# A change to a kernel

A Trainium2 kernel in Tile. Each change is traced through the code before it is run; then its result is given, and at the end why.

## The inputs

From the reference program:

~~~python
D_MODEL = 1024
BATCH = 1
SEQ = 256
DEPTH = 2
HEAD_DIM = 64
NSA_HEADS = 8
NSA_KV_HEADS = 2
NSA_GROUP = NSA_HEADS // NSA_KV_HEADS
MOBA_HEADS = 8
MIX_WIDTH = (NSA_HEADS + MOBA_HEADS) * HEAD_DIM
ROT_DIM = HEAD_DIM // 4
ROPE_THETA = 500000.0
CMP_LEN = 32
CMP_STRIDE = 16
CMP_HIDDEN = 256
SLC_BLOCK = 64
SLC_TOPN = 16
WINDOW = 512
MOBA_BLOCK = 256
MOBA_TOPK = 3
Q_BLOCK = 128
SLC_CHUNK = 128
MOBA_CHUNK = 32
D_FF = 2816
EPS = 1e-6
NEG = -1e30
FORCE_BONUS = 1e4
NSA_Q_COLS = NSA_HEADS * HEAD_DIM
NSA_KV_COLS = 3 * 2 * NSA_KV_HEADS * HEAD_DIM
NSA_GATE_COLS = NSA_HEADS * 3
MOBA_COLS = 3 * MOBA_HEADS * HEAD_DIM
IN_COLS = NSA_Q_COLS + NSA_KV_COLS + NSA_GATE_COLS + MOBA_COLS
kernel_name = "hymba_nsa_moba_macaron"
_drawn_inputs = setup_inputs
def setup_inputs(seed: int = 0) -> dict:
    key = jax.random.key(seed)
    ks = jax.random.split(key, 19)
    def w(k, shape, fan_in):
        return jax.random.normal(k, shape, jnp.float32) * fan_in ** -0.5
    def gain(k, shape):
        return 1.0 + 0.02 * jax.random.normal(k, shape, jnp.float32)
    return {
        "x": jax.random.normal(ks[0], (BATCH, SEQ, D_MODEL), jnp.float32),
        "norm_ffn1": gain(ks[1], (DEPTH, D_MODEL)),
        "w_ffn1_gate": w(ks[2], (DEPTH, D_MODEL, D_FF), D_MODEL),
        "w_ffn1_up": w(ks[3], (DEPTH, D_MODEL, D_FF), D_MODEL),
        "w_ffn1_down": w(ks[4], (DEPTH, D_FF, D_MODEL), D_FF),
        "norm_mix": gain(ks[5], (DEPTH, D_MODEL)),
        "w_in": w(ks[6], (DEPTH, D_MODEL, IN_COLS), D_MODEL),
        "pos_ck": 0.1 * jax.random.normal(ks[7], (DEPTH, CMP_LEN, HEAD_DIM), jnp.float32),
        "w_ck1": w(ks[8], (DEPTH, CMP_LEN * HEAD_DIM, CMP_HIDDEN), CMP_LEN * HEAD_DIM),
        "w_ck2": w(ks[9], (DEPTH, CMP_HIDDEN, HEAD_DIM), CMP_HIDDEN),
        "pos_cv": 0.1 * jax.random.normal(ks[10], (DEPTH, CMP_LEN, HEAD_DIM), jnp.float32),
        "w_cv1": w(ks[11], (DEPTH, CMP_LEN * HEAD_DIM, CMP_HIDDEN), CMP_LEN * HEAD_DIM),
        "w_cv2": w(ks[12], (DEPTH, CMP_HIDDEN, HEAD_DIM), CMP_HIDDEN),
        "w_out": w(ks[13], (DEPTH, MIX_WIDTH, D_MODEL), MIX_WIDTH),
        "norm_ffn2": gain(ks[14], (DEPTH, D_MODEL)),
        "w_ffn2_gate": w(ks[15], (DEPTH, D_MODEL, D_FF), D_MODEL),
        "w_ffn2_up": w(ks[16], (DEPTH, D_MODEL, D_FF), D_MODEL),
        "w_ffn2_down": w(ks[17], (DEPTH, D_FF, D_MODEL), D_FF),
        "norm_final": gain(ks[18], (D_MODEL,)),
    }
def setup_inputs(seed=0):
    import zlib
    import numpy as np
    out = dict(_drawn_inputs(seed))
    spreads = {}
    factors = {'norm_ffn1': 4.442,
     'norm_mix': 5.672,
     'pos_ck': 8.0,
     'norm_ffn2': 5.092,
     'norm_final': 8.443,
     'pos_cv': 4.621}
    for name, (base, spread) in spreads.items():
        noise = np.random.default_rng([zlib.crc32(name.encode()), seed]).standard_normal(out[name].shape)
        drawn = base * np.exp(spread * noise) if base else spread * noise
        out[name] = __import__('jax').numpy.asarray(drawn.astype(out[name].dtype))
    for name, factor in factors.items():
        out[name] = (out[name] * factor).astype(out[name].dtype)
    return out
~~~

## The kernel

This version passes the check below. Parts that the changes do not touch are left out, as marked.

~~~python
from contextlib import ExitStack
import numpy as np
import concourse.bass as bass
from concourse import mybir
from concourse._compat import with_exitstack
F32 = mybir.dt.float32
BF16 = mybir.dt.bfloat16
F32R = mybir.dt.float32r
I32 = mybir.dt.int32
AF = mybir.ActivationFunctionType
OP = mybir.AluOpType
AX = mybir.AxisListType
D, S, L, DH = 1024, 256, 2, 64
FF = 2816
KT = D // 128
NJ = FF // 128
EPS = 1e-6
TAIL = 4
WARM = 24
LAG = 3
NEG = -1e30
FLOOR = -9e29
ROT = 16
THETA = 500000.0
NC_, CS, CL = 15, 16, 32
GCOL = 280
MOBA0 = 512 + 768 + 24
NORMS = [("norm_ffn1", 0), ("norm_mix", 0), ("norm_ffn2", 0),
         ("norm_ffn1", 1), ("norm_mix", 1), ("norm_ffn2", 1), ("norm_final", None)]
PHASES = [("ffn1", 0), ("mix", 0), ("ffn2", 0), ("ffn1", 1), ("mix", 1), ("ffn2", 1)]
# ... lines 31 to 48 left out
V_SPLIT = [(0, 3), (3, 6), (6, 8)]
def unit_cols(u):
    if u[0] == "v":
        a, b = V_SPLIT[u[3]]
        return (b - a) * GCOL
    return 1024
def all_units(phases):
    return [u for ph, l in phases for u in phase_units(ph, l)]
def pair_cols(base, a, b):
    return [(base + a * DH, base + (a + 1) * DH), (base + b * DH, base + (b + 1) * DH)]
ROWS = [None] * DH
for _d in range(ROT // 2):
    ROWS[8 * _d], ROWS[8 * _d + 4] = _d, _d + ROT // 2
_rest = iter(range(ROT, DH))
ROWS = [next(_rest) if r is None else r for r in ROWS]
def unit_data(u, w):
    kind, what, l, i = u
    if kind in ("gate", "up"):
        a = w[f"w_{what}_{kind}"][l][:, i * 128:(i + 1) * 128]
        return a.reshape(KT, 128, 128).transpose(1, 0, 2)
    if kind == "down":
        return w[f"w_{what}_down"][l][i * 128:(i + 1) * 128]
    if kind == "in":
        if what == "q":
            cols = pair_cols(0, i, 4 + i)
        elif what == "kv":
            cols = [(512 + i * 128, 512 + (i + 1) * 128)]
        else:
            base = MOBA0 + (512 if what == "mk" else 0)
            cols = [(base + i * 128, base + (i + 1) * 128)]
        a = np.concatenate([w["w_in"][l][:, s:e] for s, e in cols], axis=1)
        if what != "kv" or i in (2, 4):
            a = a.reshape(D, 2, DH)[:, :, ROWS].reshape(D, 128)
        return a.reshape(KT, 128, 128).transpose(1, 0, 2)
    if kind == "v":
        a0, b0 = V_SPLIT[i]
        m = w["w_in"][l]
        a = np.concatenate([m[:, 512 + 384:512 + 512], m[:, 512 + 640:512 + 768], m[:, 1280:1304]], axis=1)
        return a.reshape(KT, 128, GCOL)[a0:b0].transpose(1, 0, 2)
    if kind == "mv":
        a = w["w_in"][l][:, MOBA0 + 1024:MOBA0 + 1536]
        return a.reshape(KT, 128, 512)[2 * i:2 * i + 2].transpose(1, 0, 2)
    if kind == "out":
        m = w["w_out"][l]
# ... lines 93 to 96 left out
def constants():
    half = ROT // 2
    inv = np.power(np.float32(THETA), -(np.arange(0, ROT, 2, dtype=np.float32) / np.float32(ROT))).astype(np.float32)
    ang = np.arange(S, dtype=np.float32)[:, None] * inv[None, :]
    cos, sin = np.cos(ang).astype(np.float32), np.sin(ang).astype(np.float32)
    C = np.ones((128, S), np.float32)
    Sg = np.zeros((128, S), np.float32)
    for h in range(2):
        for d in range(half):
            C[h * 64 + 8 * d] = C[h * 64 + 8 * d + 4] = cos[:, d]
            Sg[h * 64 + 8 * d] = -sin[:, d]
# ... lines 108 to 131 left out
CONST = constants()
# ... lines 133 to 136 left out
CONST_COLS = _o
# ... lines 138 to 141 left out
SMALL_COLS = _o
def small_data(w):
    parts = []
    for l in range(L):
        pos = np.stack([w[n][l].reshape(16, 128) for n in ("pos_ck", "pos_cv")])
        parts.append(pos.transpose(2, 0, 1).reshape(128, 32))
        k2 = w["w_ck2"][l][:, ROWS].reshape(2, 128, 1, 64)
        parts.append(np.concatenate([k2, k2], axis=2).transpose(1, 0, 2, 3).reshape(128, 256))
        parts.append(w["w_cv2"][l].reshape(2, 128, 64).transpose(1, 0, 2).reshape(128, 128))
    parts.append(w["x"][0].reshape(2, 128, D).transpose(1, 0, 2).reshape(128, 2 * D))
    return np.ascontiguousarray(np.concatenate(parts, axis=1))
def gain_data(w):
    g = [w[n] if l is None else w[n][l] for n, l in NORMS]
    return np.ascontiguousarray(np.stack([a.reshape(KT, 128) for a in g]).transpose(2, 0, 1).reshape(128, 56))
def compress_data(w):
    a = np.stack([w["w_ck1"], w["w_cv1"]], axis=1).reshape(L, 2, 4, 4, 128, 256)
    return np.ascontiguousarray(a.transpose(0, 2, 4, 1, 3, 5))
class Stream:
    def __init__(self, nc, dram, units, raw_pool, hl_pool, n_raw, n_hl):
        self.nc, self.dram, self.units = nc, dram, units
        self.raw_pool, self.raw_free = raw_pool, n_raw
        self.hl_pool, self.hl_free = hl_pool, n_hl
        self.off, o = [], 0
        for u in units:
            self.off.append(o)
            o += 128 * unit_cols(u)
        self.raw, self.parts, self.waiting = {}, {}, None
        self.at_dma = self.at_split = self.at_use = 0
    def loads(self, n=99):
        while n and self.raw_free and self.at_dma < len(self.units):
            i = self.at_dma
            c = unit_cols(self.units[i])
            t = self.raw_pool.tile([128, 1024], F32, name="wraw")
            for a, b in self.pieces(i):
                src = bass.AP(tensor=self.dram.tensor, offset=self.dram.offset + self.off[i] + a,
                              ap=[[c, 128], [1, b - a]])
                self.last = self.nc.sync.dma_start(t[:, a:b], src).ins
            self.raw[i] = t
            self.raw_free -= 1
            self.at_dma += 1
            n -= 1
    def pieces(self, i):
        c = unit_cols(self.units[i])
        return [(0, c // 2), (c // 2, c)] if i < 2 else [(0, c)]
    def split(self, n=1, reserve=0, pool=False):
        while n and self.at_split < len(self.units) and self.hl_free > reserve:
            i = self.at_split
            self.loads()
            if i not in self.raw:
                self.low()
                self.loads()
            c = unit_cols(self.units[i])
            raw = self.raw.pop(i)
            hi = self.hl_pool.tile([128, 1024], F32R, name="whi")
            lo = self.hl_pool.tile([128, 1024], F32R, name="wlo")
            for a, b in self.pieces(i):
                self.nc.scalar.copy(hi[:, a:b], raw[:, a:b])
            self.low()
            self.waiting = (i, c, raw, hi, lo, self.nc.gpsimd if pool else self.nc.vector)
            self.hl_free -= 1
            self.at_split += 1
            n -= 1
    def low(self):
        if self.waiting:
            i, c, raw, hi, lo, eng = self.waiting
            self.waiting = None
            eng.tensor_sub(lo[:, :c], raw[:, :c], hi[:, :c].bitcast(F32))
            self.parts[i] = (hi, lo)
            self.raw_free += 1
            self.loads()
    def pump(self, n=9, reserve=1, pool=False):
        self.split(n, reserve, pool)
    def use(self, *expect):
        i = self.at_use
        u = self.units[i]
        assert u == expect or u[:1] + u[2:] == expect, (u, expect)
        self.at_use += 1
        while i not in self.parts:
            if self.waiting and self.waiting[0] == i:
                self.low()
                break
            before = self.at_split
            self.split(1)
            assert self.at_split > before, "no room to split a block that is due"
        return i, self.parts[i]
    def done(self, i):
        self.parts.pop(i)
        self.hl_free += 1
@with_exitstack
def trunk(ctx, tc, xin, wst, w1st, gains, glast, cst, small, out, phases=PHASES, n_raw=5, n_hl=7):
    nc = tc.nc
    V, A, G, T = nc.vector, nc.scalar, nc.gpsimd, nc.tensor
    base = ctx.enter_context(tc.tile_pool(name="base", bufs=1))
    rawp = ctx.enter_context(tc.tile_pool(name="raw", bufs=n_raw))
    hlp = ctx.enter_context(tc.tile_pool(name="hl", bufs=n_hl))
    mp = ctx.enter_context(tc.tile_pool(name="mix", bufs=1))
    ps = ctx.enter_context(tc.tile_pool(name="ps", bufs=1, space=bass.MemoryType.PSUM))
    st = Stream(nc, wst, all_units(phases), rawp, hlp, n_raw, n_hl)
    def load_aside(dst, src):
        with tc.issue_after(st.last):
            nc.sync.dma_start(dst, src)
    BUFS = {"A": 4, "B": 2, "C": 1, "D": 1}
    def bank(tag):
        return ps.tile([128, 512], F32, name="ps" + tag, tag="ps" + tag, bufs=BUFS[tag])
    X = base.tile([128, 2, D], F32, name="X")
    XF = mp.tile([128, KT, S], F32, name="XF", tag="KM", bufs=1)
    g_t = base.tile([128, 56], F32, name="g")
    ones = base.tile([128, 1], F32, name="ones")
    warm = base.tile([128, 1], F32, name="warm")
    sm_t = base.tile([128, SMALL_COLS], F32, name="small")
    cs_t = base.tile([128, CONST_COLS], F32, name="const")
    V.memset(ones, 1.0)
    zero = base.tile([128, 256], BF16, name="zero")
    V.memset(zero, 0.0)
    idle = bank("A")
    for _ in range(WARM):
        T.matmul(idle[:, :256], zero[:, :128], zero, start=True, stop=True)
    nc.scalar.dma_start(XF[:, :2], xin[:, :2])
    nc.scalar.dma_start(g_t, gains)
    A.activation(warm, ones, AF.Square)
    st.loads(1)
    for k in range(2, KT, 2):
        nc.sync.dma_start(XF[:, k:k + 2], xin[:, k:k + 2])
    st.loads()
    nc.scalar.dma_start(cs_t[:, :128], cst[:, :128])
    def con(n):
        a, c = CONST_AT[n]
        return cs_t[:, a:a + c]
    def sml(n):
        a, c = SMALL_AT[n]
        return sm_t[:, a:a + c]
    ident = con("ident")
    gcol = g_t.rearrange("p (n k) -> p n k", n=7)
    SW = base.tile([128, 4, S], F32, name="SW")
    KC = base.tile([128, 32], F32, name="KC")
    G.memset(SW, 0.0)
    G.memset(KC, 0.0)
    state = {}
    def x_split(d, ni, eng, src):
        xh, g = state["xh"][:, d], gcol[:, ni, d:d + 1]
        if eng is A:
            A.activation(xh, src, AF.Copy, scale=g)
        else:
            V.tensor_scalar(xh, src, g, None, op0=OP.mult)
        V.scalar_tensor_tensor(state["xl"][:, d], src, g, xh.bitcast(F32), op0=OP.mult, op1=OP.subtract)
    def x_new():
        state["xh"] = base.tile([128, KT, S], F32R, name="xh")
        state["xl"] = base.tile([128, KT, S], F32R, name="xl")
    def half_of(h):
        return slice(h * 512, (h + 1) * 512)
    def x_turn(i, h):
        if h == 0:
            x_new()
        for d0 in (4 * h, 4 * h + 2):
            b = bank("A")
            for d in (d0, d0 + 1):
                for t in range(2):
                    o = (d - d0) * S + t * 128
                    T.transpose(b[:, o:o + 128], X[:, t, d * 128:(d + 1) * 128], ident)
            for d in (d0, d0 + 1):
                x_split(d, i, A, b[:, (d - d0) * S:(d - d0 + 1) * S])
    def x_add(h, o):
        if h == 0:
            state["sq"] = base.tile([128, 2, 2], F32, name="sq", bufs=2)
        for t in range(2):
            V.tensor_add(X[:, t, half_of(h)], X[:, t, half_of(h)], o[t, h])
        for t in range(2):
            q = mp.tile([128, 512], F32, name="sqt", tag="P", bufs=3)
            A.activation(q, X[:, t, half_of(h)], AF.Square, accum_out=state["sq"][:, h, t:t + 1])
    def x_norm():
        sq = state["sq"]
        G.tensor_add(sq[:, 0], sq[:, 0], sq[:, 1])
        state["rs"] = inv_rms(sq[:, 0], G)
    def x_start():
        x_new()
        sq = state["sq"] = mp.tile([128, 2, S], F32, name="sqacc", tag="P", bufs=3)
        for d in range(KT):
            x_split(d, 0, V if d in (1, 3, 6) else A, XF[:, d])
        G.tensor_mul(sq, XF[:, :2], XF[:, :2])
        for d in range(2, KT, 2):
            q = mp.tile([128, 2, S], F32, name="sqt", tag="P", bufs=3)
            if d == 2:
                G.tensor_mul(q, XF[:, d:d + 2], XF[:, d:d + 2])
            else:
                A.activation(q, XF[:, d:d + 2], AF.Square)
            G.tensor_add(sq, sq, q)
    def last_add(t, h, o):
        if (t, h) == (0, 0):
            state["sq"] = base.tile([128, 2, 2], F32, name="sq", bufs=2)
            state["yg"] = mp.tile([128, 2, D], F32, name="yg", tag="mixn", bufs=1)
        x = X[:, t, half_of(h)]
        V.tensor_add(x, x, o[t, h])
        q = mp.tile([128, 512], F32, name="sqt", tag="P", bufs=3)
        A.activation(q, x, AF.Square, accum_out=state["sq"][:, t, h:h + 1])
        V.tensor_mul(state["yg"][:, t, half_of(h)], x, state["gain"][:, half_of(h)])
    def last_norm(t):
        sq, yg = state["sq"], state["yg"]
        V.tensor_add(sq[:, t, :1], sq[:, t, :1], sq[:, t, 1:])
        rs = inv_rms(sq[:, t, :1], V)
        for h in range(2):
            y = yg[:, t, half_of(h)]
            if h:
                V.tensor_scalar(y, y, rs, None, op0=OP.mult)
            else:
                A.activation(y, y, AF.Copy, scale=rs)
            (nc.scalar, nc.sync)[h].dma_start(out[t * 128:(t + 1) * 128, half_of(h)], y)
    INV = -3.0 / 16
    def inv_rms(ss, eng):
        n = ss.shape[-1]
        v = base.tile([128, 2, 2], F32, name="nv", bufs=2)[:, :, :n]
        y = base.tile([128, 2], F32, name="ny", bufs=2)[:, :n]
        t = base.tile([128, 2], F32, name="nt", bufs=2)[:, :n]
        u = base.tile([128, 2], F32, name="nu", bufs=2)[:, :n]
        def plus_times(o, a, c, b, scale):
            if eng is V:
                V.scalar_tensor_tensor(o, a, c, b, op0=OP.add, op1=OP.mult)
            else:
                G.tensor_scalar(u, a, c, scale, op0=OP.add, op1=OP.mult)
                G.tensor_mul(o, u, b)
        eng.tensor_scalar(v[:, 0], ss, 1.0 / D, EPS, op0=OP.mult, op1=OP.add)
        eng.tensor_scalar(y.bitcast(I32), v[:, 0].bitcast(I32), -0.5, float(0x5F3759DF), op0=OP.mult, op1=OP.add)
        eng.tensor_scalar(v[:, 1], v[:, 0], 9.0 / 64, None, op0=OP.mult)
        eng.tensor_mul(t, y, y)
        eng.tensor_mul(t, t, v[:, 0])
        plus_times(t, t, -10.0 / 3, t, 1.0)
        plus_times(y, t, 5.0, y, 1.0)
        eng.tensor_mul(t, y, y)
        eng.tensor_mul(t, t, v[:, 1])
        plus_times(y, t, -3.0, y, INV)
        return y
    def norm_start():
        b = bank("D")
        sq = state["sq"]
        G.tensor_add(sq[:, 0], sq[:, 0], sq[:, 1])
        for blk in range(2):
            T.matmul(b[:, blk:blk + 1], sq[:, 0, blk * 128:(blk + 1) * 128], ones, start=True, stop=True)
        ss = base.tile([128, 2], F32, name="ss")
        V.tensor_copy(ss, b[:, :2])
        state["rs"] = inv_rms(ss, G)
    def norm_bcast(half):
        b = bank("D")
        for blk in range(2):
            T.matmul(b[:, blk * 128:(blk + 1) * 128],
                     state["rs"][:, blk:blk + 1].to_broadcast([128, 128]), ident, start=True, stop=True)
        r = base.tile([128, S], F32, name="rbc")
        A.copy(r, b[:, :S])
        state["rbc"] = r
        if half:
            r5 = base.tile([128, S], F32, name="rbc5")
            A.activation(r5, b[:, :S], AF.Copy, scale=0.5)
            state["rbc5"] = r5
    def load_gain():
        state["gain"] = mp.tile([128, D], F32, name="gain", tag="KM", bufs=1)
        load_aside(state["gain"], bass.AP(tensor=glast.tensor, offset=glast.offset, ap=[[0, 128], [1, D]]))
        V.tensor_scalar(state["gain"], state["gain"], INV, None, op0=OP.mult)
    def three(o, hi, lo, xh, xl, first, last):
        T.matmul(o, hi, xh, start=first, stop=False, skip_group_check=True)
        T.matmul(o, hi, xl, start=False, stop=False, skip_group_check=True)
        T.matmul(o, lo, xh, start=False, stop=last, skip_group_check=True)
    def across(o, t, parts, hi, lo, first, last):
        c = slice(t * 128, (t + 1) * 128)
        T.matmul(o, parts[:, 0, c], hi, start=first, stop=False, skip_group_check=True)
        T.matmul(o, parts[:, 1, c], hi, start=False, stop=False, skip_group_check=True)
        T.matmul(o, parts[:, 0, c], lo, start=False, stop=last, skip_group_check=True)
    def blk128(t, k):
        return t[:, k * 128:(k + 1) * 128]
    def feature_pair(o, us, interleave=False, by_part=False, late=None):
        xh, xl = state["xh"], state["xl"]
        if by_part:
            for i, u in enumerate(us):
                hi, lo = u[1]
                for n in range(KT + 2 * LAG):
                    for p, (w, x) in enumerate(((hi, xh), (hi, xl), (lo, xh))):
                        k = n - p * LAG
                        if 0 <= k < KT:
                            T.matmul(o[:, i * S:(i + 1) * S], blk128(w, k), x[:, k], start=i == p == k == 0,
                                     stop=p == 2 and k == KT - 1, skip_group_check=True)
                st.done(u[0])
            return
        order = [(k, i) for k in range(KT) for i in range(len(us))] if interleave else \
                [(k, i) for i in range(len(us)) for k in range(KT)]
        for n, (k, i) in enumerate(order):
            if late and n == 4:
                late()
            hi, lo = us[i][1]
            three(o[:, i * S:(i + 1) * S], blk128(hi, k), blk128(lo, k), xh[:, k], xl[:, k], n == 0, k == KT - 1)
        for u in us:
            st.done(u[0])
    def ffn(pi, name, l):
        nxt = pi + 1
        gu_tags = ["B", "B", "C", "D"]
        pend = {}
        H = {}
        def gu(j):
            b = bank(gu_tags[j % 4])
            u0 = st.use("gate", name, l, j)
            u1 = st.use("up", name, l, j)
            feature_pair(b, [u0, u1], interleave=j == 0 and pi > 0, by_part=j == 0 and pi == 0,
                         late=state.pop("late", None))
            pend[j] = b
        def evac(j):
            b = pend.pop(j)
            n = 0 if j == NJ - 1 else 1
            s = mp.tile([128, S], F32, name="hs", tag="PT", bufs=5)
            hp = mp.tile([128, 2, S], F32R, name="hp", tag="qs", bufs=6)
            hh, hl = hp[:, 0], hp[:, 1]
            V.tensor_mul(s, b[:, :S], state["rbc"])
            A.activation(s, s, AF.Silu)
            G.tensor_mul(s, s, state["rbc5"])
            st.split(n)
            V.tensor_mul(s, s, b[:, S:])
            A.copy(hh, s)
            st.split(n)
            V.tensor_sub(hl, s, hh.bitcast(F32))
            st.split(3 - 2 * n)
            H[j] = hp
        acc = {}
        last = nxt == len(phases)
        def down(j, u, t, h):
            if j == 0:
                acc[t, h] = bank("A")
            hi, lo = u[1]
            across(acc[t, h], t, H[j], hi[:, half_of(h)], lo[:, half_of(h)], j == 0, j == NJ - 1)
        def down_all(j):
            u = st.use("down", name, l, j)
            for h in range(2):
                for t in range(2):
                    down(j, u, t, h)
            st.done(u[0])
            del H[j]
        def down_tail():
            js = range(NJ - TAIL, NJ)
            us = {j: st.use("down", name, l, j) for j in js}
            if last:
                for t in range(2):
                    for h in range(2):
                        for j in js:
                            down(j, us[j], t, h)
                        last_add(t, h, acc)
                    last_norm(t)
            else:
                for h in range(2):
                    for j in js:
                        if h == 1 and j == NJ - TAIL // 2:
                            x_turn(nxt, 0)
                        for t in range(2):
                            down(j, us[j], t, h)
                    x_add(h, acc)
                def late():
                    x_turn(nxt, 1)
                    x_norm()
                state["late"] = late
            for j in js:
                st.done(us[j][0])
                del H[j]
        for p in range(NJ // 2):
            gu(2 * p)
            if p == 0:
                if pi == 0:
                    norm_start()
                st.split(1)
                gu(1)
                norm_bcast(True)
                evac(0)
                evac(1)
# ... lines 507 to 509 left out
            evac(2 * p + 1)
            for j in (2 * p - 2, 2 * p - 1) if p < NJ // 2 - 2 else ():
                down_all(j)
            if pi == 0 and p == 2:
                load_aside(cs_t[:, 128:], cst[:, 128:])
                load_aside(sm_t, small[:, :SMALL_COLS])
                load_aside(X.rearrange("p t d -> p (t d)"), small[:, SMALL_COLS:])
            if last:
                if p == 4:
                    load_gain()
            elif phases[nxt][0] == "mix" and p >= 5 and p < 9:
                load_w1(l, p - 5)
            st.split(1)
# ... lines 523 to 525 left out
    def load_w1(l, p):
        if p == 0:
            a = mp.tile([128, 2, 2, 1024], F32, name="W1a", tag="KM", bufs=1)
            state["w1"] = [a[:, 0], a[:, 1]]
        else:
            tag = "mixn" if p == 2 else "late"
            if p >= 2:
                state["w1"].append(mp.tile([128, 2, 1024], F32, name="W1" + tag, tag=tag, bufs=1))
        load_aside(state["w1"][p], w1st[l, p].rearrange("p v i f -> p v (i f)"))
    def mixer(pi, l):
        nxt = pi + 1
        RW = lambda n: mp.tile([128, 4, S], F32, name=n, tag="rw", bufs=3)
        xh, xl = state["xh"], state["xl"]
        def feature_one(o, u, first):
            hi, lo = u[1]
            for k in range(KT):
                three(o, blk128(hi, k), blk128(lo, k), xh[:, k], xl[:, k], first and k == 0, k == KT - 1)
            st.done(u[0])
        def rope_begin(b, raw, sw, ro, ctab):
            src = b.rearrange("p (a t) -> p a t", a=2)
            A.copy(raw, src)
            A.dma_start(sw[0:128:8], raw[4:128:8])
            A.dma_start(sw[4:128:8], raw[0:128:8])
            V.tensor_mul(ro, src, ctab[:, None, :].to_broadcast([128, 2, S]))
        def rope_end(sw, ro, stab):
            G.tensor_mul(sw, sw, stab[:, None, :].to_broadcast([128, 2, S]))
            G.tensor_add(ro, ro, sw)
        QS = {}
        def stack_q(src, key):
            t = mp.tile([128, 2, S], F32R, name="qs", tag="qs", bufs=6)
            A.copy(t[0:64, 0], src[0:64])
            A.copy(t[64:128, 1], src[64:128])
            V.tensor_sub(t[64:128, 0], src[0:64], t[0:64, 0].bitcast(F32))
            V.tensor_sub(t[0:64, 1], src[64:128], t[64:128, 1].bitcast(F32))
            QS[key] = t
        W1 = state.pop("w1")
        HID = bank("C")
        def compress(p):
            w = W1[p].rearrange("p v (i f) -> p v i f", i=4)
            for i2 in range(0, 4, 2):
                for par in range(2):
                    for kv in range(2):
                        i = 4 * p + i2 + par
                        r0 = kv * 64 + par * 32
                        T.matmul(HID[r0:r0 + 32, :S], Fk[kv][:, i, :], w[:, kv, i2 + par, :],
                                 start=i < 2, stop=i >= 14)
        KK = [mp.tile([128, 2, 2, 2, 128], F32R, name=f"KK{g}", bufs=1) for g in range(2)]
        half = (slice(0, 64), slice(64, 128))
        def stack_k():
            for g in range(2):
                src = rotk[half[g]].rearrange("p a (b t) -> p b a t", b=2)
                A.copy(KK[g][half[g], 0], src)
                V.tensor_sub(KK[g][half[g], 1], src, KK[g][half[g], 0].bitcast(F32))
        def repeat_k():
            for g in range(2):
                A.dma_start(KK[g][half[1 - g]].bitcast(F32), KK[g][half[g]].bitcast(F32))
        vb = []
        def nsa_v(i):
            a, e = V_SPLIT[i]
            if i == 0:
                vb.extend([bank("A"), bank("A")])
            u = st.use("v", l, i)
            hi, lo = u[1]
            for k in range(a, e):
                c = slice((k - a) * GCOL, (k - a + 1) * GCOL)
                for blk in range(2):
                    t = slice(blk * 128, blk * 128 + 128)
                    o = vb[blk][:, :GCOL]
                    T.matmul(o, xh[:, k, t], hi[:, c], start=k == 0, stop=False, skip_group_check=True)
                    T.matmul(o, xl[:, k, t], hi[:, c], start=False, stop=False, skip_group_check=True)
                    T.matmul(o, xh[:, k, t], lo[:, c], start=False, stop=k == KT - 1, skip_group_check=True)
            st.done(u[0])
            st.pump()
        A.activation(warm, ones, AF.Exp)
        b0 = bank("A")
        feature_pair(b0, [st.use("in", l, 0), st.use("in", l, 1)], interleave=True,
                     late=state.pop("late"))
        Fk = [mp.tile([128, 16, 32], F32, name=f"F{kv}", tag="F", bufs=2) for kv in range(2)]
        for kv in range(2):
            G.memset(Fk[kv][:, :, 31], 0.0)
            a, c = SMALL_AT[f"pos{l}"]
            G.tensor_copy(Fk[kv][:, :, 30], sm_t[:, a + kv * 16:a + kv * 16 + 16])
        st.pump()
        rawq, rotq, rawk = RW("rawq"), RW("rotq"), RW("rawk")
        rotk = rawk[:, 2:4]
        b1 = bank("A")
        feature_one(b1[:, :S], st.use("in", l, 0), True)
        st.pump()
        rs = state["rs"]
        rs8 = mp.tile([128, 2], F32, name="rs8", bufs=2)
        nrs = mp.tile([128, 2], F32, name="nrs", bufs=2)
        G.tensor_scalar(rs8, rs, DH ** -0.5, None, op0=OP.mult)
        G.tensor_scalar(nrs, rs, -1.0, None, op0=OP.mult)
        feature_one(b1[:, S:], st.use("in", l, 1), False)
        rope_begin(b1, rawq[:, 0:2], SW[:, 0:2], rotq[:, 0:2], con("C"))
        st.pump()
        b2 = bank("A")
        feature_one(b2[:, :S], st.use("in", l, 2), True)
        norm_bcast(False)
        rbc = state["rbc"]
        CK = mp.tile([128, S], F32, name="CK", bufs=1)
        SK = mp.tile([128, S], F32, name="SK", bufs=1)
        G.tensor_mul(CK, con("C"), rbc)
        G.tensor_mul(SK, con("Sg"), rbc)
        st.pump()
        feature_one(b2[:, S:], st.use("in", l, 4), False)
        for kv in range(2):
            for g in range(2):
                src = b0[g * 64:(g + 1) * 64, kv * S:(kv + 1) * S]
                rb = rbc[g * 64:(g + 1) * 64]
                for par in range(2):
                    def blocks(a):
                        return bass.AP(tensor=a.tensor, offset=a.offset + par, ap=[list(a.ap[0]), [2, 16], [16, NC_]])
                    V.tensor_mul(Fk[kv][par * 64:(par + 1) * 64, :, g * NC_:(g + 1) * NC_], blocks(src), blocks(rb))
        rope_begin(b2, rawk[:, 0:2], SW[:, 2:4], rotk, CK)
        st.pump()
        b3 = bank("A")
        feature_one(b3[:, :S], st.use("in", l, 2), True)
        compress(0)
        rope_end(SW[:, 0:2], rotq[:, 0:2], con("Sg"))
        for r in (0, 1):
            stack_q(rotq[:, r], r)
        st.pump()
        feature_one(b3[:, S:], st.use("in", l, 3), False)
        compress(1)
        rope_begin(b3, rawq[:, 2:4], SW[:, 0:2], rotq[:, 2:4], con("C"))
# ... lines 652 to 660 left out
        hid = mp.tile([128, S], F32, name="hid", tag="PT", bufs=5)
        A.copy(hid, HID[:, :S])
        nsa_v(2)
        cmp_ = {}
        def c_hidden():
            b = bank("A")
            for ft in range(2):
                T.matmul(b[:, ft * 64:(ft + 1) * 64], hid[:, ft * 128:(ft + 1) * 128], con("sel"), start=True, stop=True)
            hxt = mp.tile([128, 2, 128], F32, name="hxt", tag="PT", bufs=5)
            hx, ht = hxt[:, 0], hxt[:, 1]
            A.copy(hx, b[:, :128])
            G.tensor_mul(ht, hx, hx)
            G.tensor_scalar(ht, ht, 0.044715, 1.0, op0=OP.mult, op1=OP.add)
            G.tensor_mul(ht, ht, hx)
            A.activation(ht, ht, AF.Tanh, scale=float(np.sqrt(2 / np.pi)))
            G.tensor_scalar(ht, ht, 0.5, 0.5, op0=OP.mult, op1=OP.add)
            gh = mp.tile([128, 2, 5, 32], F32, name="gh", tag="PT", bufs=5)
# ... lines 678 to 683 left out
        def c_kv():
            gh = cmp_["gh"]
            b = bank("A")
            w2k = sml(f"w2k{l}").rearrange("p (f c) -> p f c", f=2)
            w2v = sml(f"w2v{l}").rearrange("p (f c) -> p f c", f=2)
# ... lines 689 to 695 left out
            VC = late[:, 1536:].rearrange("p (a d) -> p a d", a=8)
# ... lines 697 to 699 left out
        def c_scores():
            b = bank("A")
            for blk in range(2):
                for r in range(4):
                    c = (blk * 4 + r) * 32
                    T.matmul(b[:, c:c + 32], rawq[:, r, blk * 128:(blk + 1) * 128], KC, start=True, stop=True)
            P = mp.tile([128, 2, 8, 16], F32, name="Pc", bufs=1)
            m = mp.tile([128, 2, 8], F32, name="mc", bufs=1)
# ... lines 708 to 718 left out
        def c_normalize():
            P, m = cmp_["p"], cmp_["m"]
            V.tensor_reduce(m, P, axis=AX.X, op=OP.add)
            V.reciprocal(m, m)
            for blk in range(2):
                g = GT[:, 1 - blk].rearrange("p (g r t) -> p r g t", g=2, r=4)[:, :, :, 0]
                mv = m[:, blk].rearrange("p (r g) -> p r g", r=4)
                V.scalar_tensor_tensor(mv, mv, 1.0, g, op0=OP.min, op1=OP.mult)
            flat = P.rearrange("p b h n -> p (b h) n")
            mb = m.rearrange("p b h -> p (b h)")[:, :, None].to_broadcast([128, 16, 16])
            V.tensor_mul(flat, flat, mb)
        def c_transpose():
            b = bank("A")
            P = cmp_["p"]
            for blk in range(2):
                T.transpose(b[:, blk * 128:(blk + 1) * 128], P[:, blk].rearrange("p h n -> p (h n)"), ident)
            t = mp.tile([128, S], F32, name="PcT", bufs=1)
            A.copy(t, b[:, :S])
            cmp_["pT"] = t
        PR, PT = {}, {}
        m0, m1 = con("mask")[:, 128:], con("mask")
        def softmax(key, s1, s0, nb, gates):
            P = mp.tile([128, 3, 2, 128], F32, name="P", tag="P", bufs=3)[:, :, :nb]
            m = mp.tile([128, 2, nb], F32, name=f"mx{nb}", bufs=3)
            nm = mp.tile([128, 2, nb], F32, name=f"nm{nb}", bufs=3)
            sm = mp.tile([128, 2, nb], F32, name=f"sm{nb}", bufs=3)
# ... lines 745 to 753 left out
        def normalize(key):
            P, sm, nb, gates = PR[key]
            V.reciprocal(sm, sm)
            if gates is None:
                V.tensor_scalar(sm, sm, 1.0, None, op0=OP.min)
            else:
                V.scalar_tensor_tensor(sm, sm, 1.0, gates, op0=OP.min, op1=OP.mult)
            for r in range(nb):
                G.tensor_mul(P[:, 0:2, r], P[:, 0:2, r], sm[:, 0, r:r + 1, None].to_broadcast([128, 2, 128]))
                G.tensor_mul(P[:, 2, r], P[:, 2, r], sm[:, 1, r:r + 1].to_broadcast([128, 128]))
        def transpose_p(key, tag):
            P, _, nb, _ = PR.pop(key)
            for r in range(nb):
                b = bank(tag)
                for o, s in ((0, 2), (1, 0), (2, 1)):
                    T.transpose(b[:, o * 128:(o + 1) * 128], P[:, s, r], ident)
                t = mp.tile([128, 384], F32, name="PT", tag="PT", bufs=5)
                A.copy(t, b[:, :384])
                PT[key, r] = t
        def pv(o, va, vb_, ta, tb, start):
            for i, (v, t) in enumerate(((va, ta), (vb_, tb))):
                T.matmul(o[i * 64:(i + 1) * 64, :S], v(0), t[:, :S], start=start, stop=False, skip_group_check=True)
            for i, (v, t) in enumerate(((va, ta), (vb_, tb))):
                T.matmul(o[i * 64:(i + 1) * 64, 128:S], v(1), t[:, S:], start=False, stop=True, skip_group_check=True)
        def mix_out(o, parts):
            A.copy(parts[:, 0], o[:, :S])
            V.tensor_sub(parts[:, 1], o[:, :S], parts[:, 0].bitcast(F32))
        def nsa_s(h):
            r, g = divmod(h, 2)
            q = QS[r]
            s1, s0 = bank("B"), bank("C")
            for p in range(2):
                T.matmul(s1, q[:, g, 128:], KK[g][:, p].rearrange("p b r t -> p (b r t)"), start=p == 0, stop=p == 1)
            for p in range(2):
                T.matmul(s0[:, :S], q[:, g, :128], KK[g][:, p, 0].rearrange("p r t -> p (r t)"),
                         start=p == 0, stop=p == 1)
            c = g * 12 + r * 3 + 1
            softmax(h, s1.rearrange("p (b r t) -> p b r t", b=2, r=2), s0[:, :S].rearrange("p (r t) -> p r t", r=2),
                    2, GT[:, :, c:c + 2])
        def nsa_t(h):
            transpose_p(h, "A")
        def nsa_pv(r):
            o = bank("D")
            for br in range(2):
                def v(g):
                    return lambda k: VN[:, k, br * 128 + g * 64:br * 128 + g * 64 + 64]
                pv(o, v(0), v(1), PT.pop((2 * r, br)), PT.pop((2 * r + 1, br)), br == 0)
            T.matmul(o[:, :S], cmp_["vc"][:, r], cmp_["pT"], start=False, stop=True, skip_group_check=True)
            mix_out(o, mxn[:, r])
        KM = mp.tile([128, 4, 2, 2, S], F32R, name="KM", tag="KM", bufs=1)
        late = mp.tile([128, 2048], F32, name="late", tag="late", bufs=1)
        VN = late[:, :512].rearrange("p (b c) -> p b c", b=2)
        MV = late[:, 512:1536].rearrange("p (b c) -> p b c", b=2)
        cur, ends, stacks, reps = {}, [], [], []
        def m_feat(which, i):
            if i == 0:
                cur["rot"] = RW("rot" + which)
            if i % 2 == 0:
                cur["b"] = bank("A")
            feature_one(cur["b"][:, (i % 2) * S:(i % 2 + 1) * S], st.use("in", l, i), i % 2 == 0)
            if i % 2 == 1:
                h = i // 2
                raw = mp.tile([128, 2, S], F32, name="mraw", tag="F", bufs=2)
                tabs = (CK, SK) if which == "mk" else (con("C"), con("Sg"))
                sw, ro = SW[:, 2 * h:2 * h + 2], cur["rot"][:, 2 * h:2 * h + 2]
                rope_begin(cur["b"], raw, sw, ro, tabs[0])
                ends.append((which, h, sw, ro, tabs[1]))
            st.pump()
        def m_end():
            e = ends.pop(0)
            rope_end(*e[2:])
            stacks.append(e[:2] + e[3:4])
        def m_stack():
            which, h, ro = stacks.pop(0)
            if which == "mq":
                for a in range(2):
                    stack_q(ro[:, a], ("m", 2 * h + a))
                return
            K = KM[:, 2 * h:2 * h + 2]
            for a in range(2):
                A.copy(K[half[a], :, a, 0], ro[half[a]])
                V.tensor_sub(K[half[a], :, a, 1], ro[half[a]], K[half[a], :, a, 0].bitcast(F32))
            reps.append(K)
        def m_repeat():
            K = reps.pop(0)
            for a in range(2):
                A.dma_start(K[half[1 - a], :, a].bitcast(F32), K[half[a], :, a].bitcast(F32))
        def m_v(i):
            if i == 0:
                cur["vb"] = [bank("A"), bank("A")]
            u = st.use("mv", l, i)
            hi, lo = u[1]
            for k in (2 * i, 2 * i + 1):
                c = slice((k % 2) * 512, (k % 2 + 1) * 512)
                for blk in range(2):
                    t = slice(blk * 128, blk * 128 + 128)
                    o = cur["vb"][blk]
                    T.matmul(o, xh[:, k, t], hi[:, c], start=k == 0, stop=False, skip_group_check=True)
                    T.matmul(o, xl[:, k, t], hi[:, c], start=False, stop=False, skip_group_check=True)
                    T.matmul(o, xh[:, k, t], lo[:, c], start=False, stop=k == KT - 1, skip_group_check=True)
            st.done(u[0])
            st.pump()
            if i == 3:
                for blk in range(2):
                    A.activation(MV[:, blk], cur["vb"][blk], AF.Copy, scale=rs[:, blk:blk + 1])
        GT = mp.tile([128, 2, 24], F32, name="GT", bufs=1)
        for blk in range(2):
            A.activation(GT[:, 1 - blk], vb[blk][:, S:GCOL], AF.Exp, scale=nrs[:, blk:blk + 1])
        V.tensor_scalar(GT, GT, 1.0, None, op0=OP.add)
# ... lines 863 to 865 left out
        mxn = mp.tile([128, 4, 2, S], F32R, name="mixn", tag="mixn", bufs=1)
# ... lines 867 to 914 left out
        def mix_part(k):
            return mxn[:, k] if k < 4 else mxm[(k - 4) // 2][:, k % 2]
        wo = {}
        def out_block(k, t, h):
            if k not in wo:
                wo[k] = st.use("out", l, k)
            if k == 0:
                acc[t, h] = bank("A")
            hi, lo = wo[k][1]
            across(acc[t, h], t, mix_part(k), hi[:, half_of(h)], lo[:, half_of(h)], k == 0, k == 7)
        def moba_s(h):
            i, a = divmod(h, 2)
            q = QS["m", i]
            s = bank("B")
            for o, t in ((0, 1), (256, 0)):
                for p in range(2):
                    T.matmul(s[:, o:o + S], q[:, a, t * 128:(t + 1) * 128], KM[:, i, a, p], start=p == 0, stop=p == 1)
            softmax(("m", h), s[:, :S].rearrange("p (b r t) -> p b r t", b=2, r=1),
                    s[:, S:S + 128].rearrange("p (r t) -> p r t", r=1), 1, None)
        def moba_t(h):
            transpose_p(("m", h), "C")
        def moba_pv(i):
            o = bank("D")
            def v(a):
                return lambda k: MV[:, k, (2 * i + a) * 64:(2 * i + a + 1) * 64]
            pv(o, v(0), v(1), PT.pop((("m", 2 * i), 0)), PT.pop((("m", 2 * i + 1), 0)), True)
            mix_out(o, mix_part(4 + i))
        def part(k, e):
            for t in range(2):
                out_block(k, t, e)
            if e:
                st.done(wo[k][0])
            st.pump()
        normalize(7)
# ... lines 949 to 1009 left out
        for k in (6, 7):
            st.done(wo[k][0])
        def late():
            x_turn(nxt, 1)
            x_norm()
        state["late"] = late
    st.split(1, pool=True)
    st.low()
    x_start()
    st.split(n_hl - 1)
    for pi, (ph, l) in enumerate(phases):
        if ph == "mix":
            mixer(pi, l)
        else:
            ffn(pi, ph, l)
def layout(w, phases=PHASES):
    a = {}
    a["in_x"] = np.ascontiguousarray(w["x"][0].T.reshape(KT, 128, S).transpose(1, 0, 2))
    units = all_units(phases)
    flat = np.empty(sum(128 * unit_cols(u) for u in units), np.float32)
# ... lines 1030 to 1041 left out
def kernel(**inputs):
# ... lines 1043 to 1045 left out
    arrays = layout({n: np.asarray(v) for n, v in inputs.items()})
    nc = bacc.Bacc("TRN2", target_bir_lowering=False, num_devices=1)
    args = [nc.dram_tensor(n, a.shape, mybir.dt.from_np(a.dtype), kind="ExternalInput").ap()
            for n, a in arrays.items()]
    args.append(nc.dram_tensor("out_x", (S, D), F32, kind="ExternalOutput").ap())
    with tile.TileContext(nc, schedule_with_timeline_sim=True) as tc:
        trunk(tc, *args)
    r = run_bass_kernel_spmd(nc, [arrays], core_ids=[0])
    return r.results[0]["out_x"].reshape(1, S, D)
~~~

## The check

Each version is built for the chip and then run in the instruction-level simulator with its race detector on. The run must end, and the outputs must be finite and agree with the reference within bounds. A version can fail by a data race, a semaphore race, a deadlock, NaN or inf, wrong values, a read of memory that it has not written, or a refusal by the build. The simulator fills memory that was never written with NaN and refuses most reads of bytes that still belong to an earlier tile. Tile gives a tile its slot at its first write; tiles of one tag take their slots in the order in which the code first writes them, while other ready work may be reordered; a deadlock over slots is found when the kernel is built.

## Change 1, to the kernel above

~~~diff
--- before.py
+++ after.py
@@ -285,8 +285,8 @@
             V.tensor_scalar(xh, src, g, None, op0=OP.mult)
         V.scalar_tensor_tensor(state["xl"][:, d], src, g, xh.bitcast(F32), op0=OP.mult, op1=OP.subtract)
     def x_new():
-        state["xh"] = base.tile([128, KT, S], F32R, name="xh")
-        state["xl"] = base.tile([128, KT, S], F32R, name="xl")
+        state["x2"] = x2 = base.tile([128, KT, 2, S], F32R, name="x2")
+        state["xh"], state["xl"] = x2[:, :, 0], x2[:, :, 1]
     def half_of(h):
         return slice(h * 512, (h + 1) * 512)
     def x_turn(i, h):
@@ -370,7 +370,7 @@
         plus_times(y, t, -3.0, y, INV)
         return y
     def norm_start():
-        b = bank("D")
+        b = bank("A")
         sq = state["sq"]
         G.tensor_add(sq[:, 0], sq[:, 0], sq[:, 1])
         for blk in range(2):
@@ -379,7 +379,7 @@
         V.tensor_copy(ss, b[:, :2])
         state["rs"] = inv_rms(ss, G)
     def norm_bcast(half):
-        b = bank("D")
+        b = bank("A" if half else "D")
         for blk in range(2):
             T.matmul(b[:, blk * 128:(blk + 1) * 128],
                      state["rs"][:, blk:blk + 1].to_broadcast([128, 128]), ident, start=True, stop=True)
@@ -405,54 +405,73 @@
         T.matmul(o, parts[:, 0, c], lo, start=False, stop=last, skip_group_check=True)
     def blk128(t, k):
         return t[:, k * 128:(k + 1) * 128]
-    def feature_pair(o, us, interleave=False, by_part=False, late=None):
+    def feature_pair(o, us, late=None):
         xh, xl = state["xh"], state["xl"]
-        if by_part:
+        for k in range(KT):
+            if late and k == 2:
+                late()
             for i, u in enumerate(us):
                 hi, lo = u[1]
-                for n in range(KT + 2 * LAG):
-                    for p, (w, x) in enumerate(((hi, xh), (hi, xl), (lo, xh))):
-                        k = n - p * LAG
-                        if 0 <= k < KT:
-                            T.matmul(o[:, i * S:(i + 1) * S], blk128(w, k), x[:, k], start=i == p == k == 0,
-                                     stop=p == 2 and k == KT - 1, skip_group_check=True)
-                st.done(u[0])
-            return
-        order = [(k, i) for k in range(KT) for i in range(len(us))] if interleave else \
-                [(k, i) for i in range(len(us)) for k in range(KT)]
+                three(o[:, i * S:(i + 1) * S], blk128(hi, k), blk128(lo, k), xh[:, k], xl[:, k], k == i == 0,
+                      k == KT - 1)
+        for u in us:
+            st.done(u[0])
+    def wide(o, hi, lo, k, first, last):
+        x = state["x2"][:, k]
+        T.matmul(o, hi, x.rearrange("p a t -> p (a t)"), start=first, stop=last, skip_group_check=True)
+        T.matmul(o[:, S:], lo, x[:, 0], start=False, stop=last, skip_group_check=True)
+    def wide_pair(os, us, late=None):
+        order = [(k, i) for k in range(KT) for i in range(2)] if late else [(k, i) for i in range(2) for k in range(KT)]
         for n, (k, i) in enumerate(order):
             if late and n == 4:
                 late()
             hi, lo = us[i][1]
-            three(o[:, i * S:(i + 1) * S], blk128(hi, k), blk128(lo, k), xh[:, k], xl[:, k], n == 0, k == KT - 1)
+            wide(os[i], blk128(hi, k), blk128(lo, k), k, k == 0, k == KT - 1)
         for u in us:
+            st.done(u[0])
+    def first_pair(os, us):
+        xh, xl = state["xh"], state["xl"]
+        for o, u in zip(os, us):
+            hi, lo = u[1]
+            for n in range(KT + 2 * LAG):
+                for p, (w, x, c) in enumerate(((hi, xh, 0), (hi, xl, S), (lo, xh, S))):
+                    k = n - p * LAG
+                    if 0 <= k < KT:
+                        T.matmul(o[:, c:c + S], blk128(w, k), x[:, k], start=p == k == 0,
+                                 stop=p != 1 and k == KT - 1, skip_group_check=True)
             st.done(u[0])
     def ffn(pi, name, l):
         nxt = pi + 1
-        gu_tags = ["B", "B", "C", "D"]
+        gu_tags = ["BB", "CD"]
         pend = {}
         H = {}
         def gu(j):
-            b = bank(gu_tags[j % 4])
+            b = [bank(t) for t in gu_tags[j % 2]]
             u0 = st.use("gate", name, l, j)
             u1 = st.use("up", name, l, j)
-            feature_pair(b, [u0, u1], interleave=j == 0 and pi > 0, by_part=j == 0 and pi == 0,
-                         late=state.pop("late", None))
+            if j == 0 and pi == 0:
+                first_pair(b, [u0, u1])
+            else:
+                wide_pair(b, [u0, u1], late=state.pop("late", None))
             pend[j] = b
         def evac(j):
             b = pend.pop(j)
             n = 0 if j == NJ - 1 else 1
-            s = mp.tile([128, S], F32, name="hs", tag="PT", bufs=5)
+            s = mp.tile([128, 2, S], F32, name="hs", tag="PT", bufs=5)
+            g, u = s[:, 0], s[:, 1]
             hp = mp.tile([128, 2, S], F32R, name="hp", tag="qs", bufs=6)
             hh, hl = hp[:, 0], hp[:, 1]
-            V.tensor_mul(s, b[:, :S], state["rbc"])
-            A.activation(s, s, AF.Silu)
-            G.tensor_mul(s, s, state["rbc5"])
+            for o, d in zip(b, (g, u)):
+                A.copy(d, o[:, S:])
+                V.tensor_add(d, d, o[:, :S])
+            G.tensor_mul(g, g, state["rbc"])
+            A.activation(g, g, AF.Silu)
+            G.tensor_mul(g, g, state["rbc5"])
             st.split(n)
-            V.tensor_mul(s, s, b[:, S:])
-            A.copy(hh, s)
+            V.tensor_mul(g, g, u)
+            A.copy(hh, g)
             st.split(n)
-            V.tensor_sub(hl, s, hh.bitcast(F32))
+            V.tensor_sub(hl, g, hh.bitcast(F32))
             st.split(3 - 2 * n)
             H[j] = hp
         acc = {}
@@ -598,8 +617,7 @@
             st.pump()
         A.activation(warm, ones, AF.Exp)
         b0 = bank("A")
-        feature_pair(b0, [st.use("in", l, 0), st.use("in", l, 1)], interleave=True,
-                     late=state.pop("late"))
+        feature_pair(b0, [st.use("in", l, 0), st.use("in", l, 1)], late=state.pop("late"))
         Fk = [mp.tile([128, 16, 32], F32, name=f"F{kv}", tag="F", bufs=2) for kv in range(2)]
         for kv in range(2):
             G.memset(Fk[kv][:, :, 31], 0.0)
~~~

### Trace

1. The diff, in order.
 - `x_new`: one tile `x2` [128, KT, 2, S] F32R in `base` replaces tags `xh` and `xl`; the two names become views of it.
 - `norm_start`: PSUM tag D becomes A. `norm_bcast`: A when `half`, else D.
 - `feature_pair`: loses `interleave` and `by_part`; always k outer, i inner; `late` at k == 2.
 - New `wide`, `wide_pair`, `first_pair`: one whole bank per unit, columns 0:256 and 256:512 summed later.
 - `ffn`: `gu_tags` is "BB"/"CD"; `gu` takes two banks; `evac` sums halves and uses `hs` [128, 2, S] in tag PT.
 - `mixer`: the `feature_pair` call drops `interleave`.

2. `x2` views. `state["xh"]` is `x2[:, :, 0]`, so `[:, d]` is 256 contiguous floats at d·512 and `xl` sits at d·512+256. `x_split` writes both for d = 0..7: from `x_start` for phase 0, and from `x_turn(…, 0)` (d 0–3) plus `x_turn(…, 1)` (d 4–7) later. Is anything read under the name `state["x2"]` before it is written? `x_new` sets all three names together, and `wide` reads `x2[:, k]`, the exact bytes of `xh[:, k]` and `xl[:, k]`. Old size is 8 KiB + 8 KiB, new is 16 KiB. One buffer means the next `x_new` waits for all readers of the old tile; `x_turn(nxt, 0)` is emitted in `down_tail`, after every `gu`, so all those readers are earlier in the code. Closed.

3. `wide` arithmetic. At k = 0, `T.matmul(o, hi, x.rearrange(...), start=first…)` writes all 512 columns: hi·xh in 0:256 and hi·xl in 256:512. Then `o[:, S:]` gets lo·xh with `start=False`; the bits were set by the matmul just before, so it adds. For k = 3 both add. At k = 7 the first carries `stop=True` and the second still adds after it. Does that stop freeze the group? The Trainium skill states that `last_mm` has no observable effect and acts as flags 0, and `skip_group_check=True` is passed. The sum of both halves is hi·xh + hi·xl + lo·xh, the same three products as `three`. N = 512 is one bank, and the moving maximum is 512. F32R operands of 512 columns already appear in `across`. Closed by the flags.

4. `first_pair`, phase 0, j = 0. n = 0: p = 0, k = 0, `start` true on columns 0:256, which clears the bits of that whole bank. n = 3: p = 0, k = 3, then p = 1, k = 0 into `o[:, S:]` with `start=False`: bits clear there, so it overwrites. n = 6: p = 2, k = 0 adds in 256:512. n = 13: p = 2, k = 7 ends. Every (p, k) occurs once. Each unit has its own bank, so the second `start` cannot clear the first's bits. Correct.

5. `feature_pair` in `mixer`. `k == i == 0` starts once on columns 0:256 of `b0`; i = 1, k = 0 finds clear bits in 256:512 and overwrites. The old interleaved order called `late` at n = 4, which is k = 2, i = 0: the same place. `late` writes d 4–7, first read at k = 4. In `wide_pair` with `late`, the order is k outer and n = 4 is again k = 2; without it, all of x2 is already written. `first_pair` takes no `late`, and phase 0 has none. Does another caller still pass `interleave`? The printed code has only these two; the left-out lines are not guessed at.

6. PSUM slots. Budget A 4, B 2, C 1, D 1 = 8 banks. Trip p = 0: gu(0) takes B, B; gu(1) takes C, D; then `norm_bcast(True)` needs a bank. Under the old tag D it would wait for the copy and the add in evac(1) that read that bank, which come later; the new tag A avoids that. A in phase 0: `idle`, norm_start, norm_bcast, then four `acc`, then two from `x_turn(…, 0)`. `ss` copies norm_start's bank; `rbc` and `rbc5` copy norm_bcast's; `idle` has no later reader. So the four `acc` find slots with no consumer behind them. In later ffn phases the A order is four `acc`, two from `x_turn(…, 0)`, two from `late`, then norm_bcast: `x_add(0)` frees the h = 0 banks, `x_add(1)` the others, and `x_split` frees x_turn's. Each release is emitted earlier. Trip p = 1: gu(2) wants B, B, released by evac(0), already emitted; gu(3) wants C, D, released by evac(1). Lines 507–509 are left out, but trip 0 empties `pend` and the printed evac(2p+1) closes each trip. The last trip uses BB for 20 and CD for 21. `mixer` then finds D for `norm_bcast(False)` and C for HID freed by evac(21). No cycle.

7. `evac`. `A.copy(d, o[:, S:])` reads PSUM into SBUF; `V.tensor_add(d, d, o[:, :S])` has one PSUM input, which is allowed. Could ScalarE and VectorE meet in one bank? The add reads `d`, which the copy writes, so it waits for that copy; the next copy reads the other bank. `G.tensor_mul(g, g, rbc)` touches only SBUF, so the PSUM ban on GpSimd is respected. `u` and `g` are both written before use. Value: silu(g·rbc)·rbc5·u, as before. `hh`, `hl` are unchanged.

8. Space: `hs` grows to 2048 B, so PT's five slots grow from 1536 B to 2048 B, +2560 B. In bytes: base without const about 35328 (X 8192, x2 16384, SW 4096, small 3328, rbc pair 2048, rest small); raw 20480; hl 57344; mix: KM 16384, P 9216, mixn 8192, late 8192, qs 12288, PT 10240, rw 12288, F 4096, KK 8192, CK/SK 2048, Pc/PcT/mc 2112, small ones about 900, so 94144. Sum 207296. The limit is about 208 KiB, leaving about 5,500 for `const` and unseen tiles. Visible constants: ident 128, C 256, Sg 256, sel apparently 64, mask apparently 256: 960 columns, 3840 B. That leaves about 1.7 KiB. `CONST_COLS` and the `mxm` tiles are left out, so the total cannot be completed; what is printed fits. This remains a residual risk.

9. `st.use` still takes gate then up, and `st.done` follows both units, per unit in `first_pair`, as `by_part` did. The split counts in `evac` are unchanged, so hl slots keep their rhythm.

10. Weighing: no printed line gives a fault. The riskiest new access is the `o[:, S:]` accumulation alongside the 512-wide matmul, closed by `start=first` covering the whole bank first. The remaining doubt is the SBUF total, which would be a build refusal. The forecast is a pass.

Verdict before the run: it passes the check (chance of passing: 83 in 100).

### Result

The version passed the check. It also gave the right result on a Trainium2 chip.

## Why change 1 passed

A near version was refused by the build:

~~~text
AssertionError: tensor_tensor: in0 and in1 cannot both be in PSUM; an instruction reads at most one non-scalar input from PSUM (copy one to SBUF first)
  line 1069, in kernel: trunk(tc, *args)
  line 1041, in trunk: ffn(pi, ph, l)
  line 523, in ffn: evac(0)
  line 465, in evac: V.tensor_add(d, o[:, :S], o[:, S:])
~~~

From that version to this one:

~~~diff
--- before.py
+++ after.py
@@ -463,5 +463,6 @@
             hh, hl = hp[:, 0], hp[:, 1]
             for o, d in zip(b, (g, u)):
-                V.tensor_add(d, o[:, :S], o[:, S:])
+                A.copy(d, o[:, S:])
+                V.tensor_add(d, d, o[:, :S])
             G.tensor_mul(g, g, state["rbc"])
             A.activation(g, g, AF.Silu)
~~~

The place where the new layout could most easily break is the summing of its two halves. Each bank holds hi·xh in columns 0:256 and hi·xl plus lo·xh in 256:512, so `evac` must add two slices of one PSUM tile.

The version does it with `A.copy(d, o[:, S:])` and then `V.tensor_add(d, d, o[:, :S])`. The copy puts one half in SBUF, so VectorE has a single PSUM tensor input. The add reads `d`, which the copy writes, so it follows the copy and ScalarE and VectorE do not read the bank together.

The near version differs only there: `V.tensor_add(d, o[:, :S], o[:, S:])`. The build stopped at that line, called from `evac(0)`: "in0 and in1 cannot both be in PSUM". The deciding rule, at most one PSUM tensor input per VectorE instruction, is in the message and in the Trainium skill's PSUM page. That page adds that a chip reads the second such input as zeros with no error. For the near version this was not run, since the build gave no program.

The accumulation holds as well: `start=first` on the 512-wide matmul covers the whole bank before `T.matmul(o[:, S:], lo, …, start=False…)` adds.

The trace in hindsight. The forecast was right. Step 7 decided it: "one PSUM input, which is allowed" is the rule that the near version broke, and the order of copy and add closes the bank conflict. Steps 3 and 4 close the accumulation. The recount of step 8 gives the same 207296 B, and 3840 B for 960 constant columns. That step rested on a guess for the mask's width and on left-out tiles. Step 6 rightly places `norm_bcast` in later ffn phases too: in the printed lines `if pi == 0:` covers only `norm_start()`, and `norm_bcast(True)` runs at `p == 0` of every ffn phase. The result settles the doubts on SBUF space and on PSUM slots.

To carry over. When a change splits a sum over two column ranges of a PSUM tile, check that the VectorE instruction joining them takes only one tensor input from PSUM, and that the ScalarE copy feeding it is ordered before it by a data dependency.
